# A change to a kernel

A Trainium2 kernel in raw Bass. Each change is traced through the code before it is run; then its result is given, and at the end why.

## The inputs

From the reference program:

~~~python
D_MODEL = 1024
BATCH = 1
SEQ = 256
DEPTH = 2
GRID_W = 64
CTX_LEN = 256
BLOCK = 128
WINDOW = 128
ROPE_THETA = 10000.0
A_HQ = 8
A_HKV = 2
A_HD = 64
B_H = 4
B_HD = 64
B_VD = 2 * B_HD
C_HQ = 8
C_HKV = 2
C_HD = 128
N_EXPERTS = 16
N_GROUPS = 4
EXPERTS_PER_GROUP = N_EXPERTS // N_GROUPS
TOP_K = 2
D_EXPERT = 512
N_EVEN = (DEPTH + 1) // 2
N_ODD = DEPTH // 2
ALPHA = (2 * DEPTH) ** 0.25
BETA = (8 * DEPTH) ** -0.25
LN_EPS = 1e-5
QK_EPS = 1e-6
SUBLN_EPS = 1e-5
EVEN_SPLITS = (A_HQ * A_HD, A_HKV * A_HD, A_HKV * A_HD, B_H * 2 * B_HD, B_H * 2 * B_HD, B_H * B_VD)
EVEN_IN = sum(EVEN_SPLITS)
EVEN_OUT = A_HQ * A_HD + B_H * B_VD
ODD_SPLITS = (C_HQ * C_HD, C_HKV * C_HD, C_HKV * C_HD)
ODD_IN = sum(ODD_SPLITS)
ODD_OUT = C_HQ * C_HD
DEPTH_2 = 4
N_MIXERS = 3
N_META = 16
NORM_EPS = 1e-6
FOX_HEADS = 16
FOX_HEAD_DIM = D_MODEL // FOX_HEADS
FOX_Q_BLOCK = 128
FOX_IN = 4 * D_MODEL + FOX_HEADS
GLA_HEADS = 4
GLA_DK = D_MODEL // 2 // GLA_HEADS
GLA_GATE_RANK = 16
def setup_inputs(seed=0):
    out = dict(first_inputs(seed))
    for name, value in second_inputs(seed + 1).items():
        if name != "x":
            out[name + "_2"] = value
    return out
def setup_inputs(seed=0):
    import zlib
    import numpy as np
    out = dict(_drawn_inputs(seed))
    spreads = {}
    factors = {'sink_logits': 8.0,
     'lam_k1': 8.0,
     'lam_q2': 5.041,
     'lam_k2': 6.836,
     'subln_g': 5.642,
     'q_norm_g': 8.0,
     'k_norm_g': 8.0,
     'fox_q_gain_2': 8.0,
     'fox_k_gain_2': 8.0,
     'gla_o_gain_2': 4.885,
     'gdn_o_gain_2': 7.314}
    for name, (base, spread) in spreads.items():
        noise = np.random.default_rng([zlib.crc32(name.encode()), seed]).standard_normal(out[name].shape)
        drawn = base * np.exp(spread * noise) if base else spread * noise
        out[name] = jnp.asarray(drawn.astype(out[name].dtype))
    for name, factor in factors.items():
        out[name] = (out[name] * factor).astype(out[name].dtype)
    return out
~~~

## The kernel

This version passes the check below. Parts that the changes do not touch are left out, as marked.

~~~python
from contextlib import ExitStack
import numpy as np
import concourse.bass as bass
from concourse import mybir
F32 = mybir.dt.float32
F32R = mybir.dt.float32r
U32 = mybir.dt.uint32
ACT = mybir.ActivationFunctionType
ALU = mybir.AluOpType
AX_X = mybir.AxisListType.X
P = 128
D = 1024
# ... lines 13 to 35 left out
LEVELS = 7
SMALL_COLS = [
    ("cond", KC * 2), ("b_mod", 96), ("ident", 128), ("ln_g", 32), ("ln_b", 32), ("norm_mix", 32), ("norm_ffn", 32),
# ... lines 39 to 44 left out
    ("levels", LEVELS * 128), ("group_rank", 4), ("expert_rank", 16), ("slots", P), ("entry", 16), ("eps", 6),
# ... lines 46 to 78 left out
def shape_constants():
    c = {}
    i = np.arange(P)
    c["ident"] = np.eye(P, dtype=np.float32)
# ... lines 83 to 95 left out
    c["levels"] = lv.reshape(P, LEVELS * P)
# ... lines 97 to 105 left out
    def mark(self, *name):
        self.n += 1
        self.numbers[name] = self.n
        return 1
    def at(self, *name):
        return self.numbers.get(name, 1)
class Core:
    def __init__(self, nc, ctx, dram, values):
# ... lines 114 to 117 left out
        self.X = self.sbuf("X", [P, KC, T1])
        with ExitStack() as scope:
            self.H = scope.enter_context(nc.sbuf_tensor("H", [P, KC, T1], F32))
# ... lines 121 to 133 left out
            self.room = scope.enter_context(nc.sbuf_tensor("room", [P, self.room_size], F32))
# ... lines 135 to 140 left out
        with ExitStack() as scope:
            def split(name, shape):
                return [scope.enter_context(nc.sbuf_tensor(f"{name}_{part}", shape, F32R)) for part in ("hi", "lo")]
# ... lines 144 to 146 left out
            self.AT = [scope.enter_context(nc.sbuf_tensor(f"act_T_{part}", [P, 2, P], F32R)) for part in ("hi", "lo")]
# ... lines 148 to 198 left out
        at, n = SMALL_AT[name]
        return self.small[0:rows, at:at + n]
    def carve(self, sizes, reserve=0):
        at, out = 0, {}
# ... lines 203 to 219 left out
        at = view.offset - self.room[:].offset
        n = view.shape[2]
        return [self.room_part[:, at + k * n + T.start:at + k * n + T.stop] for k in range(KC)]
    def mod(self, layer, part, k, stream):
        c = layer * 48 + part * 8 + k
# ... lines 225 to 252 left out
    def mark(self, *name):
        return self.count.mark(self.stage, *name)
    def at(self, *name):
        return self.count.at(self.stage, *name)
# ... lines 257 to 262 left out
        self.tensor_done, self.scalar_done, self.vector_done = (x.count.sem for x in (self.pe, self.act, self.dve))
# ... lines 264 to 278 left out
class ModSlots:
    PER_LAYER = 6 * D // WIDE
    SIDE = 4
    def __init__(self, core, first, n, at=None, banks=(4, 5, 7), turned=6):
# ... lines 283 to 334 left out
    def begin(self, dve):
# ... lines 336 to 338 left out
        dve.tensor_reduce(self.pick, c.s("ident").rearrange("p (g s) -> p s g", g=self.SIDE)[:, 0:2, :], AX_X, ALU.add)\
# ... lines 340 to 359 left out
class Modulation(Stage):
# ... lines 361 to 363 left out
    def sync(self, sp):
# ... lines 365 to 367 left out
        sp.dma_start(c.X[:], c.dram["xT"]).then_inc(c.x_in, 16)
# ... lines 369 to 381 left out
class Project(Stage):
# ... lines 383 to 441 left out
    def vector(self, dve):
        c, T = self.c, slice(self.t0, self.t1)
        def lower(s):
            hi, lo = self.slot_parts(s)
            for half in range(2):
                W = slice(half * SLOT // 2, (half + 1) * SLOT // 2)
                dve.wait_ge(c.hi_done, self.L0 + 2 * s + half + 1)
                dve.tensor_tensor(lo[:, W], c.ring[:, (self.g0 + s) % SLOTS, W], hi[:, W].bitcast(F32), ALU.subtract)\
# ... lines 450 to 453 left out
        for k in range(KC):
            dve.wait_ge(self.scalar_done, self.act.at("src", k))
            hi, lo = (p[k][:, T] for p in self.parts)
            dve.tensor_tensor(lo, self.src[:, k, T], hi.bitcast(F32), ALU.subtract)\
# ... lines 458 to 464 left out
def twice(dst):
    return lambda act, ps: act.activation(dst, ps.rearrange("p (g d) -> p g d", g=2).unsqueeze(2).to_broadcast(list(dst.shape)),
# ... lines 467 to 507 left out
    def __init__(self, core, items, eps, sq, rs, after=1.0, halves=None, mods=None):
        super().__init__(core)
        self.mods = mods
        self.after = after
        self.items, self.sq, self.rs = items, sq, rs
        at = min(range(len(EPS)), key=lambda j: abs(EPS[j] * after * after / eps - 1.0))
# ... lines 514 to 567 left out
class HeadRoots(Stage):
# ... lines 569 to 571 left out
        self.heads, self.gain, self.sq, self.root, self.column, self.after, self.mods = heads, gain, sq, root, column, after, mods
        at = min(range(len(EPS)), key=lambda j: abs(EPS[j] * after * after / eps - 1.0))
        self.eps = core.s("eps")[:, at:at + 1]
    def tensor(self, pe):
# ... lines 576 to 586 left out
        for h in range(self.HEADS):
            for q in range(self.SIDE):
                one = c.s("ident")[:, 32 * q + h:32 * q + h + 1].to_broadcast([P, P])
# ... lines 590 to 615 left out
class Attention(Stage):
    def __init__(self, core, items, p, s, pT, cols, mods=None, single=0):
# ... lines 618 to 684 left out
    def tensor(self, pe):
        c, N = self.c, len(self.items)
        ident = c.s("ident")
        for step in range(self.steps_through(3)):
# ... lines 689 to 712 left out
            for i in self.due(step, 2):
                it = self.items[i]
                for m, u in enumerate(self.buffers[i]):
# ... lines 716 to 718 left out
                    for b, (lo, n) in enumerate(self.blocks(it)):
                        tr = pe.transpose(c.ps[0:n, 4 + u, b * P:b * P + it["rows"]],
                                          self.p[0:it["rows"], self.home(i, m), lo:lo + n], ident[0:it["rows"], 0:it["rows"]])
# ... lines 722 to 860 left out
        for q, at in enumerate((384, 256)):
# ... lines 862 to 887 left out
class LayerNorm(Stage):
    MEAN, MEANS, SQUARES, ROOTS = 4, 5, 6, 7
    X_SCALAR = {True: (5, 6, 7), False: (0, 1, 2, 3, 4, 5)}
    def __init__(self, core, layer, which, streams, nxt, shift_to=None, mods=None):
# ... lines 892 to 896 left out
        self.layer, self.which, self.streams, self.nxt, self.shift_to = layer, which, streams, nxt, shift_to
# ... lines 898 to 907 left out
    def x_out(self, k):
        at = self.t0 if self.shift_to is None else self.shift_to
        return self.c.X[:, k, at:at + self.tn]
    def quarters(self):
        return [(q, self.t0 + q * self.w) for q in range(4)]
    def z(self, dve, k, y):
        c = self.c
        for st, s0 in self.streams:
            u = slice(s0, s0 + 256)
            ins = dve.scalar_tensor_tensor(c.ACC[:, k, u], y[:, s0 - self.t0:s0 - self.t0 + 256], self.gate(k, st), c.X[:, k, u],
# ... lines 918 to 929 left out
    def spread(self, pe, bank, rows):
        c = self.c
        for q, _ in self.quarters():
            mm = pe.matmul(c.ps[:, bank, q * self.w:(q + 1) * self.w], c.s("ident")[:, 32 * q:32 * q + 1].to_broadcast([P, P]), rows,
# ... lines 934 to 949 left out
    def tail_scalar(self, act):
# ... lines 951 to 977 left out
        if self.shift_to is not None:
            act.activation(c.X[:, :, 0:META], c.s("meta").rearrange("p (k t) -> p k t", k=KC), ACT.Copy)
    def columns_vector(self, dve):
        c = self.c
        if self.nxt:
            layer, part = self.nxt
            at, col = layer * 48 + part * 8, self.layer * 16 + self.which * 8
# ... lines 985 to 993 left out
    def tail_vector(self, dve):
# ... lines 995 to 998 left out
        for k in range(KC):
            dve.tensor_tensor(c.ACC[:, k, t], c.ACC[:, k, t], c.ps[:, self.MEANS, 0:self.tn], ALU.subtract)\
# ... lines 1001 to 1032 left out
class Router(Stage):
# ... lines 1034 to 1039 left out
    def ahead(self, dve):
        dve.tensor_reduce(self.m["side"], self.c.s("ident").rearrange("p (g h) -> p h g", g=4)[:, 0:16, :], AX_X, ALU.add)\
# ... lines 1042 to 1046 left out
    def tensor(self, pe):
        c, nt, ln = self.c, self.nt, self.behind
        at = SMALL_AT["w_router"][0]
# ... lines 1050 to 1055 left out
        def turn(b):
# ... lines 1057 to 1059 left out
            for k in range(4):
                tr = pe.transpose(c.ps[:, 5 + b % 3, k * P:(k + 1) * P],
                                  c.H[:, 4 * half + k, self.t0 + t * P:self.t0 + (t + 1) * P], c.s("ident"))
# ... lines 1063 to 1085 left out
        for t in range(nt):
            tr = pe.transpose(c.ps[0:16, 1, t * P:(t + 1) * P], self.m["g"][:, t, :], c.s("ident"))
# ... lines 1088 to 1108 left out
    def vector(self, dve):
# ... lines 1110 to 1117 left out
        bias = c.s("b_router").unsqueeze(1).to_broadcast([P, nt, 16])
# ... lines 1119 to 1131 left out
        mxb4 = mx.unsqueeze(2).to_broadcast([P, nt, 4])
        mxb16 = mx.unsqueeze(2).to_broadcast([P, nt, 16])
        step(dve.reduce_max(mx, gv, AX_X))
        step(dve.tensor_tensor(g2v, gv, mxb4, ALU.is_ge))
        step(dve.tensor_tensor(g2v, g2v, c.s("group_rank").unsqueeze(1).to_broadcast([P, nt, 4]), ALU.mult))
        step(dve.reduce_max(mx, g2v, AX_X))
        step(dve.tensor_tensor(g2v, g2v, mxb4, ALU.is_ge))
        member = g2.unsqueeze(2).to_broadcast([P, nt * 4, 4])
        step(dve.tensor_tensor(v, v, member, ALU.mult))
        step(dve.tensor_scalar(g3, g2, -1.0, BIG, ALU.add, ALU.mult))
        step(dve.tensor_tensor(v, v, g3.unsqueeze(2).to_broadcast([P, nt * 4, 4]), ALU.add))
        rank = c.s("expert_rank").unsqueeze(1).to_broadcast([P, nt, 16])
# ... lines 1144 to 1163 left out
        for j in range(2):
            for w in range(2):
                dve.tensor_tensor(words[:, :, j, w, :], picks[j], entry[:, :, j, w].unsqueeze(2).to_broadcast([P, nt, 16]), ALU.mult)
# ... lines 1167 to 1188 left out
class FeedForward(Stage):
    def __init__(self, core, t0, tn, groups, gate, up, down, gates=0):
# ... lines 1191 to 1225 left out
    def at(v, i, per_round):
        return v if i is None else v + i * per_round
# ... lines 1228 to 1253 left out
    def tensor(self, pe):
# ... lines 1255 to 1257 left out
        X = slice(0, tn)
# ... lines 1259 to 1262 left out
        def wide(kind, n, i=None):
            wh, wl = split_slot(kind, n, i, KC)
            for u in range(2):
# ... lines 1266 to 1272 left out
                for k in range(KC):
                    if n == 0 and kind == "G" and u == 0:
                        pe.wait_ge(self.vector_done, self.dve.at("H", k))
                    pe.matmul(out, wh[:, k, M], Hh[:, k, X], start=(k == 0), stop=False)
                    pe.matmul(out, wh[:, k, M], Hl[:, k, X], start=False, stop=False)
                    mm = pe.matmul(out, wl[:, k, M], Hh[:, k, X], start=False, stop=(k == KC - 1))
                mm.then_inc(c.mm_done, 1)
        def down(n, i=None):
            wh, wl = split_slot("D", n, i, 2)
            pe.wait_ge(c.gated_done, self.at(self.a0 + 2 * n + 2, i, 4))
            for j in range(KC):
# ... lines 1284 to 1286 left out
                for k in range(2):
                    ah, al = (a[:, 2 * (n % 2) + k, X] for a in (Ah, Al))
# ... lines 1289 to 1304 left out
    def scalar(self, act):
# ... lines 1306 to 1321 left out
        def gate_row(n, i=None):
# ... lines 1323 to 1327 left out
            row = c.dram["routes"][bass.ds(e, 1), 0:tn].to_broadcast([P, tn])
# ... lines 1329 to 1355 left out
    def vector(self, dve):
        c, tn = self.c, self.tn
        Ah, Al = c.AS
        def lower(kind, n, i=None, halves=(0, 1)):
            p = self.pos(kind, n)
            for half in halves:
# ... lines 1362 to 1364 left out
                dve.tensor_tensor(lo, c.ring[:, (self.g0 + p) % SLOTS, C], hi.bitcast(F32), ALU.subtract)\
                   .then_inc(c.lo_done, 1)
        def gated(n, i=None):
# ... lines 1368 to 1384 left out
            for u in range(2):
                dve.wait_ge(c.mul_done, product(self.ops - 1, u))
                hi = Ah[:, 2 * (n % 2) + u, 0:tn].bitcast(F32)
                dve.tensor_tensor(Al[:, 2 * (n % 2) + u, 0:tn], c.stat[:, u, 0:tn], hi, ALU.subtract)\
# ... lines 1389 to 1395 left out
        for k in range(KC):
            dve.wait_ge(self.scalar_done, self.act.at("H", k))
            dve.tensor_tensor(c.HS[1][:, k, 0:tn], c.H[:, k, self.t0:self.t0 + tn], c.HS[0][:, k, 0:tn].bitcast(F32),
                              ALU.subtract).then_inc(self.vector_done, self.dve.mark("H", k))
# ... lines 1400 to 1424 left out
class Experts(FeedForward):
# ... lines 1426 to 1502 left out
    def gathered_tensor(self, pe):
        c, N = self.c, self.N
        at = self.at
# ... lines 1506 to 1527 left out
        def rows(e, half, i=None):
# ... lines 1529 to 1532 left out
            for k in range(4):
                f = 4 * half + k
                tr = pe.transpose(c.ps[:, self.row_bank(e, half), k * P:(k + 1) * P], c.slot_tokens[:, e % 2, f * P:(f + 1) * P], c.s("ident"))
            tr.then_inc(self.rows_turned, 1)
        def turn(n, i=None):
# ... lines 1538 to 1540 left out
            for u in range(2):
                tr = pe.transpose(c.ps[:, 6, u * P:(u + 1) * P], c.stat[0:C, n % 2, u * P:(u + 1) * P], c.s("ident"))
# ... lines 1543 to 1584 left out
        for t in range(self.nt):
            pe.wait_ge(self.picks_added, t + 1)
            for half in range(2):
                for k in range(4):
                    f = 4 * half + k
                    tr = pe.transpose(c.ps[:, 2 * t + half, k * P:(k + 1) * P], c.token_out[:, 0, t, f * P:(f + 1) * P], c.s("ident"))
                tr.then_inc(self.out_turned, 1)
    def gathered_scalar(self, act):
        c, N, nt, at = self.c, self.N, self.nt, self.at
# ... lines 1594 to 1668 left out
    def gathered_vector(self, dve):
        c, N, nt, at = self.c, self.N, self.nt, self.at
        C = CAPACITY
        def lower(kind, n, i=None):
            p = self.pos(kind, n)
            for half in range(2):
# ... lines 1675 to 1677 left out
                dve.tensor_tensor(lo, c.ring[:, (self.g0 + p) % SLOTS, W], hi.bitcast(F32), ALU.subtract)\
                   .then_inc(c.lo_done, 1)
        def xlo(e, half, i=None):
            dve.wait_ge(self.xe_hi, at(2 * e + half + 1, i, 4))
            hi, lo = (x[:, e % 2, 4 * half:4 * half + 4, :] for x in self.Xe)
            dve.tensor_tensor(lo, c.ps[:, self.row_bank(e, half), :].rearrange("p (k s) -> p k s", k=4), hi.bitcast(F32), ALU.subtract)\
# ... lines 1684 to 1691 left out
        def alo(n, i=None):
            dve.wait_ge(self.ahi_done, at(n + 1, i, 4))
            dve.tensor_tensor(self.aT[1], c.ps[:, 6, 0:WIDE].rearrange("p (k s) -> p k s", k=2), self.aT[0].bitcast(F32), ALU.subtract)\
# ... lines 1695 to 1732 left out
class Normed(Stage):
# ... lines 1734 to 1737 left out
    def split_scalar(self, act):
        c = self.c
        for k in range(KC):
            if self.ready:
                self.ready(act, k)
            act.activation(self.parts[0][k], c.X[:, k, self.T], ACT.Copy, scale=self.gain[:, k:k + 1])\
               .then_inc(self.scalar_done, self.act.mark("hi", k))
            act.activation(self.sq[k], c.X[:, k, self.T], ACT.Square).then_inc(self.scalar_done, self.act.mark("sq", k))
    def split_vector(self, dve):
        for k in range(KC):
            hi, lo = (p[k] for p in self.parts)
            dve.wait_ge(self.scalar_done, self.act.at("hi", k))
            dve.scalar_tensor_tensor(lo, self.c.X[:, k, self.T], self.gain[:, k:k + 1], hi.bitcast(F32), ALU.mult, ALU.subtract)\
# ... lines 1751 to 1776 left out
class Stream:
# ... lines 1778 to 1797 left out
    def lower(self, dve, s, halves=(0, 1)):
        c = self.c
        hi, lo = self.slot_parts(s)
        for half in halves:
            W = slice(half * SLOT // 2, (half + 1) * SLOT // 2)
            dve.wait_ge(c.hi_done, self.L0 + 2 * s + half + 1)
            dve.tensor_tensor(lo[:, W], c.ring[:, (self.g0 + s) % SLOTS, W], hi[:, W].bitcast(F32), ALU.subtract)\
# ... lines 1805 to 1847 left out
class OutNorm(Stream, LayerNorm):
    def __init__(self, core, src, parts, sources, layer, streams, nxt, attention=None):
# ... lines 1850 to 1875 left out
    def split_lo(self, dve, k):
        t = slice(self.t0, self.t0 + self.tn)
        dve.wait_ge(self.scalar_done, self.act.at("hi", k))
        dve.tensor_tensor(self.parts[1][k][:, t], self.src[:, k, t], self.parts[0][k][:, t].bitcast(F32), ALU.subtract)\
# ... lines 1880 to 1900 left out
class NormProject(Stream, Normed):
    def __init__(self, core, gain, sources, items, sq, behind=None, zero=()):
# ... lines 1903 to 1912 left out
    def tensor(self, pe):
        c = self.c
        for i in range(len(self.items)):
# ... lines 1916 to 1920 left out
            if i == 3:
                pe.wait_ge(self.vector_done, self.dve.at("root"))
                for t, (t0, tn) in enumerate(TILES2):
                    mm = pe.matmul(c.ps[0:tn, 5, t:t + 1], self.rs[:, t0:t0 + tn], c.s("ident")[:, 0:1], start=True, stop=True)
# ... lines 1925 to 1969 left out
class FoxProject(NormProject):
# ... lines 1971 to 1979 left out
    def beside_tensor(self, pe, i):
        c, m = self.c, self.m
        n = self.turns.get(i + 2)
        if n is not None:
            pe.wait_ge(self.scalar_done, self.act.at("head square", n))
            if n >= 2:
                pe.wait_ge(self.scalar_done, self.act.at("head root", n - 2))
            pe.matmul(c.ps[:, 6 + n % 2, 0:self.heads[n][0].shape[1]], c.s("ones64"), self.squares[n % 4][:, 0:self.heads[n][0].shape[1]],
                      start=True, stop=True).then_inc(self.tensor_done, self.pe.mark("head sum", n))
        if i == 21:
            for k in range(KC):
                g = k % self.SIDE
                mm = pe.matmul(c.ps[32 * g:32 * g + 32, self.ROOT_BANK, 0:T2], self.wf[:, 16 * k:16 * k + 32], c.X[:, k, 0:T2],
# ... lines 1993 to 2010 left out
    def beside_scalar(self, act, i):
        c, m = self.c, self.m
        n = self.turns.get(i + 3)
        if n is not None:
            x = self.heads[n][0]
            act.wait_ge(*self.moved(n))
            if n >= 4:
                act.wait_ge(self.tensor_done, self.pe.at("head sum", n - 4))
            act.activation(self.squares[n % 4][:, 0:x.shape[1]], x, ACT.Square).then_inc(self.scalar_done, self.act.mark("head square", n))
        n = self.turns.get(i + 1)
        if n is not None:
            tn = self.heads[n][0].shape[1]
            act.wait_ge(self.tensor_done, self.pe.at("head sum", n))
            if n >= 4:
                act.wait_ge(self.vector_done, self.dve.at("head", n - 4))
            scale = self.heads[n][3]
            act.activation(self.roots[n % 4][:, 0:tn], c.ps[:, 6 + n % 2, 0:tn], ACT.Sqrt, bias=self.heads[n][4],
                           scale=1.0 / (64 * scale ** 2)).then_inc(self.scalar_done, self.act.mark("head root", n))
# ... lines 2029 to 2044 left out
    def beside_vector(self, dve, i):
        c, m = self.c, self.m
        if i == 2:
            dve.tensor_reduce(m["pick"], c.s("ident").rearrange("p (g h) -> p h g", g=self.SIDE)[:, 0:16, :], AX_X, ALU.add)\
               .then_inc(self.vector_done, self.dve.mark("pick"))
        n = self.turns.get(i)
        if n is not None:
# ... lines 2052 to 2054 left out
            dve.wait_ge(self.scalar_done, self.act.at("head root", n))
            dve.reciprocal(root, root).then_inc(self.vector_done, self.dve.mark("head root", n))
            dve.wait_ge(self.vector_done, self.dve.at("head root", n))
# ... lines 2058 to 2063 left out
            ins.then_inc(self.vector_done, self.dve.mark("head", n))
# ... lines 2065 to 2074 left out
        if i == 26:
            for t, (t0, tn) in enumerate(TILES2):
                dve.wait_ge(self.scalar_done, self.act.at("log", t))
                dve.scalar_tensor_tensor(m["lf"][0:tn, t, :], m["z"][0:tn, t, :], 0.0, m["w"][0:tn, t, :], ALU.min, ALU.subtract)\
                   .then_inc(self.vector_done, self.dve.mark("log", t))
class AddProject(Stream, Stage):
    def __init__(self, core, src, factor, sources, first, attention=None, spare=None):
# ... lines 2082 to 2095 left out
    def adder(self, k, T):
        return lambda dve, ps: dve.tensor_tensor(self.c.X[:, k, T], self.c.X[:, k, T], ps, ALU.add)
# ... lines 2098 to 2113 left out
    def split_lo(self, dve, k):
        dve.wait_ge(self.scalar_done, self.act.at("hi", k))
        dve.tensor_tensor(self.parts[1][k], self.src[k], self.parts[0][k].bitcast(F32), ALU.subtract)\
# ... lines 2117 to 2138 left out
class SwiGlu(Normed):
# ... lines 2140 to 2144 left out
        room = core.room_part
# ... lines 2146 to 2186 left out
    def at(v, i, per_round):
        return v if i is None else v + i * per_round
# ... lines 2189 to 2309 left out
    def lower(self, dve, kind, n, i=None, halves=(0, 1)):
        c, p = self.c, self.pos(kind, n)
        for half in halves:
# ... lines 2313 to 2315 left out
            dve.tensor_tensor(lo, c.ring[:, (self.g0 + p) % SLOTS, C], hi.bitcast(F32), ALU.subtract)\
# ... lines 2317 to 2319 left out
    def vector(self, dve):
# ... lines 2321 to 2328 left out
        def gated(n, i=None):
# ... lines 2330 to 2342 left out
            for u in range(2):
                done(2, u)
                dve.tensor_tensor(self.A[1][2 * (n % 2) + u], self.gates[u], self.A[0][2 * (n % 2) + u].bitcast(F32), ALU.subtract)\
                   .then_inc(c.gated_done, 1)
        def add(n, js, i=None):
            for j in js:
                dve.wait_ge(c.mm_done, self.at(self.result("D", n) + j + 1, i, 24))
                dve.wait_ge(c.add_done, self.at(self.d0 + 8 * (n - 1) + j + 1, i, 16))
                dve.tensor_tensor(c.X[:, j, T], c.X[:, j, T], c.ps[:, 4 + j % 4, 0:tn], ALU.add).then_inc(c.add_done, 1)
# ... lines 2352 to 2388 left out
class EvenProject(Stream, Stage):
# ... lines 2390 to 2409 left out
    def scalar(self, act):
# ... lines 2411 to 2413 left out
        for k in range(KC):
            for st, t0 in ((0, 0), (1, CTX)):
                ins = act.activation(self.parts[0][k][:, t0:t0 + 256], c.X[:, k, t0:t0 + 256], ACT.Identity,
# ... lines 2417 to 2422 left out
    def modulated(self, eng, k):
        c = self.c
        for st, t0 in ((0, 0), (1, CTX)):
            ins = eng.tensor_scalar(c.H[:, k, t0:t0 + 256], c.X[:, k, t0:t0 + 256], c.mod(0, 1, k, st), c.mod(0, 0, k, st),
                                    ALU.mult, ALU.add)
        return ins
    def vector(self, dve):
# ... lines 2430 to 2433 left out
        for k in range(KC):
# ... lines 2435 to 2440 left out
            dve.tensor_tensor(self.parts[1][k], c.H[:, k, :], self.parts[0][k].bitcast(F32), ALU.subtract)\
# ... lines 2442 to 2449 left out
        for layer, w in enumerate((fox[:, 0], gla, gdn, fox[:, 1])):
            gain = c.s("norm_mix")[:, layer * KC:(layer + 1) * KC].unsqueeze(2).to_broadcast([P, KC, 16])
# ... lines 2452 to 2459 left out
class EvenHeads(Stage):
# ... lines 2461 to 2490 left out
    def vector(self, dve):
# ... lines 2492 to 2511 left out
        dve.tensor_tensor(self.lam[:, 2:3], self.lam[:, 1:2], self.lam[:, 0:1], ALU.subtract)\
# ... lines 2513 to 2522 left out
class Store(Stage):
# ... lines 2524 to 2527 left out
    def sync(self, sp):
        c = self.c
        for k in range(KC):
            self.behind.added(sp, k)
            sp.dma_start(c.dram["outT"][k * P:(k + 1) * P, :], c.X[:, k, META:T2]).then_inc(c.stored, 16)
        sp.wait_ge(c.stored, 16 * KC)
class GlaProject(NormProject):
# ... lines 2535 to 2570 left out
    def beside_tensor(self, pe, i):
        c, m = self.c, self.m
        if i == 0:
            at = SMALL_AT["gla_wa"][0]
            for k in range(KC):
                g = k % 4
                mm = pe.matmul(c.ps[32 * g:32 * g + 32, self.LOW_RANK, 0:T2], c.small[:, at + 16 * k:at + 16 * k + 32],
                               c.X[:, k, 0:T2], start=(k < 4), stop=(k >= 4))
# ... lines 2579 to 2596 left out
        if i == 19:
            pe.wait_ge(self.vector_done, self.dve.at("kept", 4))
            pe.wait_ge(self.vector_done, self.dve.at("rest"))
            for t in range(2):
                t0, tn = TILES2[t]
                for h in range(4):
                    tr = pe.transpose(c.ps[0:tn, 4 + t, h * P:(h + 1) * P], m["KE"][:, h, t0:t0 + tn], c.s("ident"))
# ... lines 2604 to 2635 left out
        if i == 27:
            pe.wait_ge(self.vector_done, self.dve.at("head root"))
            for h in range(4):
                mm = pe.matmul(self.spread(h), c.s("ident")[:, 32 * h:32 * h + 1].to_broadcast([P, P]), m["hr"], start=True, stop=True)
# ... lines 2640 to 2642 left out
    def beside_scalar(self, act, i):
# ... lines 2644 to 2693 left out
        if i == 26:
            act.wait_ge(self.tensor_done, self.pe.at("squares"))
            act.activation(m["hr"], c.ps[:, self.SUMS, 0:T2], ACT.Sqrt, bias=c.s("eps")[:, 3:4], scale=1.0 / 256)\
               .then_inc(self.scalar_done, self.act.mark("head root"))
    def beside_vector(self, dve, i):
# ... lines 2699 to 2702 left out
        if i == 2:
# ... lines 2704 to 2708 left out
            levels = c.s("levels").rearrange("p (l t) -> p l t", l=LEVELS)
            for g in range(4):
                R = slice(32 * g, 32 * g + 32)
                dve.tensor_copy(m["masks"][R, 0, :], c.s("ident")[R, R])
                ins = dve.tensor_copy(m["masks"][R, 1:6, :], levels[R, 0:5, R])
# ... lines 2714 to 2717 left out
        if i == 7:
            dve.wait_ge(self.scalar_done, self.act.at("ln"))
            dve.scalar_tensor_tensor(m["g"], m["b"], 0.0, m["e"], ALU.min, ALU.subtract).then_inc(self.vector_done, self.dve.mark("g"))
# ... lines 2721 to 2726 left out
        if l is not None and l >= 0:
# ... lines 2728 to 2730 left out
            if l <= 3:
                ins = dve.tensor_tensor(e, b, b[:, :, half - 1:half].to_broadcast(list(e.shape)), ALU.subtract)
            else:
                ins = dve.tensor_tensor(e, b, b[:, :, :, half - 1:half].to_broadcast(list(e.shape)), ALU.subtract)
# ... lines 2735 to 2745 left out
        if l is not None and l <= 4:
# ... lines 2747 to 2754 left out
            ins = dve.copy_predicated(m["D"], mask.unsqueeze(1).to_broadcast([P, 8, 32]), bank[:, 0:256].rearrange("p (u t) -> p u t", u=8))
            if l <= 3:
                ins = dve.copy_predicated(m["A0"][0:META], mask[0:META, 0:META].unsqueeze(1).to_broadcast([META, 4, META]),
                                          bank[0:META, 256:256 + 4 * META].rearrange("p (h t) -> p h t", h=4))
            ins.then_inc(self.vector_done, self.dve.mark("kept", l))
        if i == 17:
            for t in range(2):
                t0, tn = TILES2[t]
                b = m["b"][:, :, t0:t0 + tn]
                ins = dve.tensor_tensor(m["KE"][:, :, t0:t0 + tn], b[:, :, tn - 1:tn].to_broadcast([P, 4, tn]), b, ALU.subtract)
# ... lines 2765 to 2773 left out
            dve.tensor_copy(m["S"][0].rearrange("p (a n) -> p a n", a=2), c.ps[:, 6:8, :]).then_inc(self.vector_done, self.dve.mark("state", 0))
# ... lines 2775 to 2778 left out
                ins = dve.scalar_tensor_tensor(m["S"][1][:, H], m["S"][0][:, H], m["ebl"][:, h:h + 1],
                                               c.ps[:, 4 + h // 2, 256 * (h % 2):256 * (h % 2) + 256], ALU.mult, ALU.add)
            ins.then_inc(self.vector_done, self.dve.mark("state", 1))
        for u in self.GATED.get(i, ()):
            if i == 27 and u == 6:
                dve.wait_ge(self.scalar_done, self.act.at("head root"))
                dve.reciprocal(m["hr"], m["hr"]).then_inc(self.vector_done, self.dve.mark("head root"))
# ... lines 2786 to 2789 left out
class GdnProject(NormProject):
# ... lines 2791 to 2810 left out
    def spread_in(self, act, dst, row, n, sem):
        rows = self.spread[row:row + n, :].rearrange("h t -> (h t)").unsqueeze(0).to_broadcast([P, n * T2])
        act.dma_start(dst, rows).then_inc(sem, 16)
    def tap(self, j, u):
        at = (u + 8) % 16 if u < 16 else u
# ... lines 2816 to 2818 left out
    def beside_tensor(self, pe, i):
        c, m = self.c, self.m
        if i == 4:
            at = SMALL_AT["gdn_wab"][0]
            for k in range(KC):
                g = k % self.SIDE
                mm = pe.matmul(c.ps[32 * g:32 * g + 32, self.LOGITS, 0:T2], c.small[:, at + 16 * k:at + 16 * k + 32],
                               c.X[:, k, 0:T2], start=(k < self.SIDE), stop=(k >= KC - self.SIDE))
# ... lines 2827 to 2835 left out
        if i == 13:
            pe.wait_ge(self.vector_done, self.dve.at("g", 2))
            for t, (t0, tn) in enumerate(TILES2):
# ... lines 2839 to 2841 left out
                mm = pe.matmul(c.ps[0:8, self.TURNED, 96 + t0:96 + t0 + tn], m["beta"][0:tn, t, :], c.s("ident")[0:tn, 0:tn],
# ... lines 2843 to 2899 left out
        for j, at in enumerate((12, 20)):
# ... lines 2901 to 2925 left out
    def beside_vector(self, dve, i):
        c, m = self.c, self.m
        if i == 2:
            dve.tensor_reduce(m["pick"], c.s("ident").rearrange("p (g h) -> p h g", g=self.SIDE)[:, 0:16, :], AX_X, ALU.add)\
# ... lines 2930 to 2946 left out
                dve.scalar_tensor_tensor(m["a"][0:tn, t, :], m["a"][0:tn, t, :], 0.0, m["w"][0:tn, t, :], ALU.max, ALU.add)\
                   .then_inc(self.vector_done, self.dve.mark("softplus", t))
            for t, (t0, tn) in enumerate(TILES2):
                dve.wait_ge(self.vector_done, self.dve.at("softplus", t))
                dve.scalar_tensor_tensor(m["g"][0:tn, t, :], m["a"][0:tn, t, :], -1.0, m["alog"][0:tn, :], ALU.mult, ALU.mult)\
                   .then_inc(self.vector_done, self.dve.mark("g", t))
        if i % 2 == 0 and 2 <= i <= 24:
            for j in range(1, 4):
                for u in (i - 2, i - 1):
                    t = self.tmp[u % 4]
                    if j == 1:
                        dve.wait_ge(self.scalar_done, self.act.at("tap", u))
                    else:
                        dve.wait_ge(self.vector_done, self.dve.at("tap", u, j - 1))
                    dve.scalar_tensor_tensor(t, self.chunk(u)[:, j:j + T2], self.tap(j, u), t, ALU.mult, ALU.add)\
                       .then_inc(self.vector_done, self.dve.mark("tap", u, j))
        for j, at in enumerate((13, 21)):
            if i == at:
                dve.wait_ge(self.scalar_done, self.act.at("root", j))
                dve.reciprocal(self.roots[j], self.roots[j]).then_inc(self.vector_done, self.dve.mark("root", j))
        for half, heads in enumerate(self.PARTS):
            H = slice(heads.start, heads.stop)
            for j, x, at, scale in ((0, "k", 18, 1.0), (1, "q", 26, P ** -0.5)):
                if i == at + half:
                    v = m[x.upper()][:, H, 3:3 + T2]
                    dve.wait_ge(c.norms_in, 16 * (j + 1))
                    dve.scalar_tensor_tensor(v, v, scale, self.norms[:, H, :], ALU.mult, ALU.mult)\
                       .then_inc(self.vector_done, self.dve.mark(x, half))
            if i == 22 + half:
                dve.wait_ge(c.betas_in, 32)
                dve.wait_ge(self.vector_done, self.dve.at("k", half))
                dve.wait_ge(self.tensor_done, self.pe.at("squares", 1))
                n = (4, 3)[half]
                dve.tensor_tensor(m["KB"][:, 4 * half:4 * half + n, :], m["K"][:, 4 * half:4 * half + n, 3:3 + T2],
                                        self.betas[:, 4 * half:4 * half + n, :], ALU.mult)
                if half:
                    dve.wait_ge(c.gates_in, 16)
                    dve.tensor_tensor(m["KB"][:, 7, :], m["K"][:, 7, 3:3 + T2], self.beta7, ALU.mult)
class GdnChunk(Stage):
    GROUPS = (range(0, 4), range(4, 8))
    def __init__(self, core, m, t):
        super().__init__(core)
        self.m, self.t = m, t
        self.t0, self.tn = TILES2[t]
        self.levels = (self.tn - 1).bit_length()
        self.last = t == 2
    def psv(self, bank, n=None):
        return self.c.ps[0:self.tn, bank:bank + 2, :].rearrange("p a (h t) -> p (a h) t", h=4)[:, :, 0:n or self.tn]
    def psg(self, bank, g, n=None, rows=None):
        return self.c.ps[0:rows or self.tn, bank + g, :].rearrange("p (h t) -> p h t", h=4)[:, :, 0:n or self.tn]
    def head(self, bank, h, n=None):
        return self.c.ps[0:self.tn, bank + h // 4, (h % 4) * P:(h % 4) * P + (n or self.tn)]
    def tensor(self, pe):
        c, m, t0, n = self.c, self.m, self.t0, self.tn
        T, T3 = slice(t0, t0 + n), slice(3 + t0, 3 + t0 + n)
        for h in range(8):
            pe.matmul(self.head(0, h), m["K"][:, h, T3], m["KB"][:, h, T], start=True, stop=True)
            mm = pe.matmul(self.head(2, h), m["K"][:, h, T3], m["Q"][:, h, T3], start=True, stop=True)
        mm.then_inc(self.tensor_done, self.pe.mark("kk"))
        for h in range(8):
            pe.transpose(self.head(4, h, P), m["K"][:, h, T3], c.s("ident"))
            mm = pe.transpose(self.head(6, h, P), m["V"][:, h, T3], c.s("ident"))
        mm.then_inc(self.tensor_done, self.pe.mark("turned"))
        pe.wait_ge(self.vector_done, self.dve.at("part", 0))
        for g, heads in enumerate(self.GROUPS):
            for h in heads:
                mm = pe.matmul(self.head(0, h), m["BT"][0:n, 0, h, 0:n], c.s("ident")[0:n, 0:n], start=True, stop=True)
            mm.then_inc(self.tensor_done, self.pe.mark("BX", 0, g))
        pe.wait_ge(self.scalar_done, self.act.at("vb"))
        if self.t > 0:
            for h in range(8):
                mm = pe.matmul(self.head(6, h, P), m["KBE"][:, h, T], m["S"][:, h, :], start=True, stop=True)
            mm.then_inc(self.tensor_done, self.pe.mark("kS"))
        for l in range(1, self.levels):
            pe.wait_ge(self.vector_done, self.dve.at("part", l))
            for g, heads in enumerate(self.GROUPS):
                pe.wait_ge(self.vector_done, self.dve.at("X", l - 1, g))
                for h in heads:
                    mm = pe.matmul(self.head(0, h), m["BT"][0:n, l % 2, h, 0:n], m["Xm"][0:n, h, 0:n], start=True, stop=True)
                mm.then_inc(self.tensor_done, self.pe.mark("BX", l, g))
# ... lines 3027 to 3033 stand in the diff
            pe.wait_ge(self.vector_done, self.dve.at("X", self.levels - 1, g))
            for h in heads:
                mm = pe.matmul(self.head(2, h, P), m["XT"][0:n, h, 0:n], m["VB"][0:n, h, :], start=True, stop=True)
            mm.then_inc(self.tensor_done, self.pe.mark("vnew", g))
        for g, heads in enumerate(self.GROUPS):
            pe.wait_ge(self.scalar_done, self.act.at("vnew", g))
            for h in heads:
                if self.t > 0:
                    pe.matmul(self.out(h), m["S"][:, h, :], m["QE"][:, h, T], start=True, stop=False)
                mm = pe.matmul(self.out(h), m["VN"][0:n, h, :], m["AT"][0:n, h, 0:n], start=(self.t == 0), stop=True)
            mm.then_inc(self.tensor_done, self.pe.mark("o", g))
            if self.t < 2:
                for h in heads:
                    mm = pe.matmul(c.ps[:, h // 4, (h % 4) * P:(h % 4 + 1) * P], m["KD"][0:n, h, :], m["VN"][0:n, h, :],
                                   start=True, stop=True)
                mm.then_inc(self.tensor_done, self.pe.mark("kv", g))
        if self.last:
            pe.wait_ge(self.vector_done, self.dve.at("column"))
            for h in range(8):
                g, r = h % 4, h // 4
                pe.wait_ge(self.scalar_done, self.act.at("square", r))
                mm = pe.matmul(c.ps[32 * g:32 * g + 32, 0, 0:T2], m["column"][:, 31 - r:63 - r], m["SQ"][:, h, :],
                               start=(r == 0), stop=(r == 1))
            mm.then_inc(self.tensor_done, self.pe.mark("sums"))
            pe.wait_ge(self.vector_done, self.dve.at("root"))
            for h in range(8):
                row = 32 * (h % 4) + h // 4
                pe.matmul(self.spread(h), c.s("ident")[:, row:row + 1].to_broadcast([P, P]), m["root"], start=True, stop=True)
    def spread(self, h):
        return self.c.ps[:, h, 0:T2]
    def out(self, h):
        return self.c.ps[:, 6 + h // 4, (h % 4) * P:(h % 4) * P + self.tn]
    def vector(self, dve):
        c, m, t0, n = self.c, self.m, self.t0, self.tn
        T = slice(t0, t0 + n)
        dve.tensor_tensor(m["bl"][0:n, :], m["BB"][0:n, :, t0 + n - 1], m["b"][0:n, self.t, :], ALU.subtract).then_inc(self.vector_done, self.dve.mark("bl"))
        for h in range(8):
            dve.tensor_scalar(m["U"][0:n, h, 0:n], m["BB"][0:n, h, T], m["b"][0:n, self.t, h:h + 1], 0.0,
                                         ALU.subtract, ALU.min).then_inc(self.vector_done, self.dve.mark("diff", h))
        dve.wait_ge(self.scalar_done, self.act.at("decay"))
        dve.wait_ge(self.tensor_done, self.pe.at("kk"))
        LT, AT, U = m["LT"][0:n, :, 0:n], m["AT"][0:n, :, 0:n], m["U"][0:n, :, 0:n]
        X, XT, BT = m["Xm"][0:n, :, 0:n], m["XT"][0:n, :, 0:n], m["BT"][0:n, :, :, 0:n]
        levels = c.s("levels").rearrange("p (l t) -> p l t", l=LEVELS)
        ident = c.s("ident")[0:n, 0:n].unsqueeze(1)
        def part(l):
            mask = levels[0:n, l, 0:n].unsqueeze(1).to_broadcast([n, 8, n])
            dve.tensor_tensor(BT[:, l % 2], LT, mask, ALU.mult).then_inc(self.vector_done, self.dve.mark("part", l))
        dve.tensor_tensor(LT, self.psv(0), U, ALU.mult).then_inc(self.vector_done, self.dve.mark("LT"))
        dve.wait_ge(self.vector_done, self.dve.at("LT"))
        part(0)
# ... lines 3085 to 3096 stand in the diff
        dve.wait_ge(self.vector_done, self.dve.at("AT0"))
        dve.tensor_tensor(AT, AT, c.s("upto")[0:n, 0:n].unsqueeze(1).to_broadcast([n, 8, n]), ALU.mult)
        if self.last:
            dve.memset(m["column"], 0.0).then_inc(self.vector_done, self.dve.mark("zeros"))
# ... lines 3101 to 3106 stand in the diff
                H = slice(2 * (l - 2), min(2 * (l - 1), 8))
                if l <= 5:
                    o = m["OT"][:, H, 0:t0]
                    dve.scalar_tensor_tensor(o, o, c.s("gdn_og"), m["G"][:, H, 0:t0], ALU.mult, ALU.mult)
            if self.t == 0:
                if l == 1:
                    dve.wait_ge(self.scalar_done, self.act.at("eb"))
                later = slice(n, T2)
                for h in range(8 * (l - 1) // (self.levels - 1), 8 * l // (self.levels - 1)):
                    dve.tensor_tensor(m["QE"][:, h, later], m["Q"][:, h, 3 + n:3 + T2], m["EB"][:, h, later], ALU.mult)
                    dve.tensor_tensor(m["KBE"][:, h, later], m["KB"][:, h, later], m["EB"][:, h, later], ALU.mult)
            for g in range(2):
# ... lines 3119 to 3128 stand in the diff
                dve.wait_ge(self.scalar_done, self.act.at("square", g))
                dve.scalar_tensor_tensor(m["OT"][:, H, t0:t0 + n], self.psg(6, g, n, P), c.s("gdn_og"), m["G"][:, H, t0:t0 + n],
                                         ALU.mult, ALU.mult)
            if self.t == 0:
                dve.wait_ge(self.tensor_done, self.pe.at("kv", g))
                dve.tensor_copy(m["S"][:, 4 * g:4 * g + 4, :], self.psg(0, g, P, P))
            if self.t == 1:
                dve.wait_ge(self.tensor_done, self.pe.at("kv", g))
                for h in heads:
                    dve.scalar_tensor_tensor(m["S"][:, h, :], m["S"][:, h, :], m["EB"][:, h, t0 + n - 1:t0 + n],
                                             self.psg(0, g, P, P)[:, h % 4, :], ALU.mult, ALU.add)
        if self.last:
            dve.wait_ge(self.scalar_done, self.act.at("root"))
            dve.reciprocal(m["root"], m["root"]).then_inc(self.vector_done, self.dve.mark("root"))
    def scalar(self, act):
        c, m, t0, n = self.c, self.m, self.t0, self.tn
        U = m["U"][0:n, :, 0:n]
        if self.t == 0:
            act.activation(m["EB"], m["BB"], ACT.Exp).then_inc(self.scalar_done, self.act.mark("eb"))
        act.wait_ge(self.vector_done, self.dve.at("bl"))
        act.activation(m["bl"][0:n, :], m["bl"][0:n, :], ACT.Exp).then_inc(self.scalar_done, self.act.mark("bl"))
        act.wait_ge(self.vector_done, self.dve.at("diff", 7))
        act.activation(U, U, ACT.Exp).then_inc(self.scalar_done, self.act.mark("decay"))
        act.wait_ge(self.tensor_done, self.pe.at("turned"))
        act.wait_ge(self.scalar_done, self.act.at("bl"))
        for h in range(8):
            ins = act.activation(m["VB"][0:n, h, :], self.head(6, h, P), ACT.Copy, scale=m["beta"][0:n, self.t, h:h + 1])
        for h in range(8):
            ins = act.activation(m["KD"][0:n, h, :], self.head(4, h, P), ACT.Copy, scale=m["bl"][0:n, h:h + 1])
        ins.then_inc(self.scalar_done, self.act.mark("vb"))
        if self.last:
            act.activation(m["SQ"][:, :, 0:t0], m["OT"][:, :, 0:t0], ACT.Square).then_inc(self.scalar_done, self.act.mark("squares before"))
        for l in range(1, self.levels):
            for g in range(2):
                H = slice(4 * g, 4 * g + 4)
                act.wait_ge(self.tensor_done, self.pe.at("BX", l, g))
                if l == 1:
                    act.wait_ge(self.vector_done, self.dve.at("AT0"))
                else:
                    act.wait_ge(self.tensor_done, self.pe.at("XBX", l - 1, g))
                act.activation(U[:, H], self.psg(0, g), ACT.Copy).then_inc(self.scalar_done, self.act.mark("BX", l, g))
        for g in range(2):
            H = slice(4 * g, 4 * g + 4)
            act.wait_ge(self.tensor_done, self.pe.at("vnew", g))
            act.activation(m["VN"][0:n, H, :], self.psg(2, g, P), ACT.Copy).then_inc(self.scalar_done, self.act.mark("vnew", g))
        for g in range(2):
            H = slice(4 * g, 4 * g + 4)
            act.wait_ge(self.tensor_done, self.pe.at("o", g))
            if self.last:
                act.activation(m["SQ"][:, H, t0:t0 + n], self.psg(6, g, n, P), ACT.Square).then_inc(self.scalar_done, self.act.mark("square", g))
            else:
                act.activation(m["OT"][:, H, t0:t0 + n], self.psg(6, g, n, P), ACT.Copy)
        if self.last:
            act.wait_ge(self.tensor_done, self.pe.at("sums"))
            act.activation(m["root"], c.ps[:, 0, 0:T2], ACT.Sqrt, bias=m["eps"], scale=1.0 / P)\
               .then_inc(self.scalar_done, self.act.mark("root"))
def first_stack(c):
    d = c.dram
    modulation = Modulation(c)
    yield modulation
    m = c.carve({"QK": (13, 512), "KZ": (4, 512), "V": (4, 768), "OT": (8, 512), "p": (6, 513),
                 "pT": (2, 512), "col": (6, 8), "lam": (4,), "sinks": (8,), "wide": (2, 512)})
    QK, KZ, V, OT = m["QK"], m["KZ"], m["V"], m["OT"]
    KZB = c.ACC
    spare = c.H[:].rearrange("p k t -> p (k t)")
    wide = m["wide"]
    m["s"] = spare[:, 0:6 * 513].rearrange("p (b k) -> p b k", b=6)
    w = d["w_in_even"]
    items = feature_items(QK, [0, 1], 0, T1, scale=64 ** -0.5)
    items.append((2, "feature", 0, P, 0, T1, move_to(QK[:, 4, :])))
    for t, (t0, tn) in enumerate(TILES1):
        items.append((2, "token", P, P, t0, tn, twice(V[:, t, 0:256].rearrange("p (g o d) -> p g o d", g=2, o=2))))
    items += feature_items(QK, [3, 4], 0, T1, first=5, scale=64 ** -0.5)
    items += feature_items(QK, [5, 6], 0, T1, first=9)
    items += token_items(V, [7, 8], TILES1, at=256)
    yield EvenProject(c, modulation, [columns(w, s * WIDE) for s in range(9)], items)
    yield EvenHeads(c, QK, KZ, KZB, m["lam"], m["s"], ModSlots(c, 8, 8))
    items = []
    halves = [slice(64 * o, 64 * o + 64) for o in range(2)]
    for h in range(0, 8, 2):
# ... lines 3209 to 3303 left out
def fox(c, j, layer, behind, first=0):
# ... lines 3305 to 3317 left out
    at = 16 * KC * j
# ... lines 3319 to 3328 left out
    for h in range(0, 16, 2):
        pair = slice((h // 2) * P, (h // 2 + 1) * P)
        for t, (t0, tn) in enumerate(TILES2):
# ... lines 3332 to 3334 left out
            items.append(dict(
                rows=P, keys=keys, heads=2,
                maps=[[(Q[R, h // 2, t0:t0 + P], KZ[h + o][R, 0:keys]),
                       (c.s("ident")[R, 64 * o + h + o:64 * o + h + o + 1].to_broadcast([64, P]), m["CT"][R, 0:keys])]
# ... lines 3339 to 3342 left out
        if h % 4 == 0 and first == 0:
            four = range(h, h + 4)
            items.append(dict(
                rows=P, keys=META, maps=[[]],
                quad=[[(Q[:, n // 2, 0:32], KZ[n][:, 0:META]), (c.s("ident")[:, n:n + 1].to_broadcast([P, 32]), m["CT"][:, 0:META])]
# ... lines 3348 to 3363 left out
    at = 2 * quarter
# ... lines 3365 to 3376 left out
def gdn(c, layer, behind):
# ... lines 3378 to 3383 left out
    m["Xm"], m["LT"], m["XT"] = (x[:, :, T2:T2 + P] for x in (c.X, c.H, c.ACC))
    m["VB"], m["KD"], m["U"], m["AT"] = (c.ext[:, j] for j in range(4))
    m["VN"], m["BT"] = m["VB"], c.ext[:, 4:6]
# ... lines 3387 to 3398 left out
    at = min(range(len(EPS)), key=lambda j: abs(EPS[j] / NORM_EPS - 1.0))
# ... lines 3400 to 3412 left out
def build(nc, dram, values, limit=None):
    with ExitStack() as ctx:
        core = Core(nc, ctx, dram, values)
# ... lines 3416 to 3421 left out
        def run(eng, part, early=None):
            for n, stage in enumerate(stages):
# ... lines 3424 to 3427 left out
                part(stage, eng)
# ... lines 3429 to 3510 left out
~~~

## The check

Each version is built for the chip and then run in the instruction-level simulator with its race detector on. The run must end, and the outputs must be finite and agree with the reference within bounds. A version can fail by a data race, a semaphore race, a deadlock, NaN or inf, wrong values, a read of memory that it has not written, or a refusal by the build. The simulator fills memory that was never written with NaN and refuses most reads of bytes that still belong to an earlier tile.

## Change 1, to the kernel above

~~~diff
--- before.py
+++ after.py
@@ -3027,7 +3027,8 @@
             for g, heads in enumerate(self.GROUPS):
                 pe.wait_ge(self.scalar_done, self.act.at("BX", l, g))
                 for h in heads:
-                    pe.matmul(self.head(2, h), m["XT"][0:n, h, 0:n], m["U"][0:n, h, 0:n], start=True, stop=True)
+                    if l + 1 < self.levels:
+                        pe.matmul(self.head(2, h), m["XT"][0:n, h, 0:n], m["U"][0:n, h, 0:n], start=True, stop=True)
                     mm = pe.matmul(self.head(4, h), m["U"][0:n, h, 0:n], m["XT"][0:n, h, 0:n], start=True, stop=True)
                 mm.then_inc(self.tensor_done, self.pe.mark("XBX", l, g))
         for g, heads in enumerate(self.GROUPS):
@@ -3085,12 +3086,12 @@
         dve.tensor_tensor(AT, self.psv(2), U, ALU.mult).then_inc(self.vector_done, self.dve.mark("AT0"))
         dve.wait_ge(self.vector_done, self.dve.at("part", 0))
         dve.tensor_tensor(XT, ident.to_broadcast([n, 8, n]), BT[:, 0], ALU.subtract)
+        part(1)
         for g in range(2):
             H = slice(4 * g, 4 * g + 4)
             dve.wait_ge(self.tensor_done, self.pe.at("BX", 0, g))
             dve.tensor_tensor(X[:, H], ident.to_broadcast([n, 4, n]), self.psg(0, g), ALU.subtract)\
                .then_inc(self.vector_done, self.dve.mark("X", 0, g))
-        part(1)
         if self.t > 0:
             dve.wait_ge(self.tensor_done, self.pe.at("kS"))
             dve.tensor_tensor(m["VB"][0:n, :, :], m["VB"][0:n, :, :], self.psv(6, P), ALU.subtract).then_inc(self.vector_done, self.dve.mark("r"))
@@ -3101,6 +3102,8 @@
             dve.wait_ge(self.vector_done, self.dve.at("zeros"))
             dve.memset(m["column"][:, 31:32], 1.0).then_inc(self.vector_done, self.dve.mark("column"))
         for l in range(1, self.levels):
+            if l + 1 < self.levels:
+                part(l + 1)
             if self.last and l >= 2:
                 if l == 2:
                     dve.wait_ge(self.scalar_done, self.act.at("squares before"))
@@ -3119,10 +3122,9 @@
                 H = slice(4 * g, 4 * g + 4)
                 dve.wait_ge(self.tensor_done, self.pe.at("XBX", l, g))
                 dve.wait_ge(self.vector_done, self.dve.at("X", l - 1, g))
-                dve.tensor_tensor(X[:, H], X[:, H], self.psg(2, g), ALU.subtract)
+                if l + 1 < self.levels:
+                    dve.tensor_tensor(X[:, H], X[:, H], self.psg(2, g), ALU.subtract)
                 dve.tensor_tensor(XT[:, H], XT[:, H], self.psg(4, g), ALU.subtract).then_inc(self.vector_done, self.dve.mark("X", l, g))
-                if g == 0 and l + 1 < self.levels:
-                    part(l + 1)
         for g, heads in enumerate(self.GROUPS):
             if self.last:
                 H = slice(4 * g, 4 * g + 4)
~~~

### Trace

1. Hunks in order.
 - Tensor, level loop: the matmul `self.head(2, h)` (banks 2-3) from XT and U is issued only when `l + 1 < self.levels`; the one into banks 4-5 stays, with its `XBX` increment.
 - Vector, before the loop: `part(1)` moves from after the X level-0 loop to before it. It writes `BT[:, 1]`, reads LT, and marks `part,1`.
 - Vector, loop top: `part(l + 1)` is issued at the start of level l, writing `BT[:, (l+1) % 2]`.
 - Vector, loop end: the X update reading banks 2-3 is skipped at the last level; the `part(l + 1)` after g == 0 is removed.

2. Level counts: `levels = (tn - 1).bit_length()`. T2 and META suggest tiles of 16 and 128 tokens; META = 16 gives 4 levels, 128 gives 7, matching `LEVELS = 7`. `part` at most reaches index levels-1 = 6, within the mask table.

3. BT slots. Slot 0 holds part 0, 2, 4, 6; slot 1 holds part 1, 3, 5. Readers on the tensor queue: level 0 matmuls read `m["BT"][0:n, 0, h, 0:n]` and increment `BX,0,g`; level l reads `l % 2` and increments `BX,l,g`. XT initialisation reads `BT[:, 0]` on Vector.

4. Does moved `part(1)` overwrite anything live? Slot 1 was last read within this chunk by nobody; in the previous chunk by its odd levels, the last being 3 (4 levels) or 5 (7 levels). The previous chunk's Vector work waited on `XBX` of every level, which follows Scalar's `BX,l,g`, which follows those matmuls. So that reuse is ordered. LT was complete at `dve.wait_ge(self.vector_done, self.dve.at("LT"))`.

5. Does `part(2)` at the top of l = 1 overwrite slot 0 while level 0 is reading? The matmuls of level 0 finish with `BX,0,g`, g = 0 and 1. Vector waited for both in the X level-0 loop before reaching the level loop. XT's Vector read of `BT[:, 0]` lies several instructions earlier on the same strict FIFO, and it is a read before a write. Slot 0 is free.

6. `part(3)` at the top of l = 2 writes slot 1. Level 1 reads slot 1 and ends with `BX,1,0` and `BX,1,1`. At the end of l = 1 Vector waited on `XBX,1,0` and `XBX,1,1`. Tensor issues `XBX,1,1` after `act.at("BX", 1, 1)`, which Scalar marks after waiting `BX,1,1`. Both groups of level 1 are thus complete. Formerly the write came after only g = 0's `XBX`; the new place is later, hence stricter. Middle trip l = 4: part 5 writes slot 1, level 3 done by `XBX,3,1`. Last: l = 5 issues part 6 and l = 6 issues none.

7. Can it deadlock? Level l on Tensor waits `part,l` and `X,l-1,g`. Part l is issued at the top of Vector's l-1, before any wait on `XBX,l-1`. For l = 1, `part(1)` sits before the `BX,0` waits, which need only `part,0`. No cycle appears. The Vector waits between for `squares before` or `eb` were already on that path, and part now precedes them.

8. Semaphore counts: `mark` assigns numbers by code order on Vector, and `at` looks them up. `part,1` now precedes `X,0,0`; `part,l+1` precedes `X,l,0`. Does a waiter relying on numbers in order lose anything? Tensor waits both `part,l` and `X,l-1,g` explicitly, and each value is its own. All increments come from Vector, so the counter stays single-engine. Marks are not lost: the removed X update had no `then_inc`.

9. Did the old numbering cover some other read? XT at l = 1 is read by Vector: the g loop waits `X,l-1,g`, which is numbered after the XT initialisation and after part 1, so the XT write is covered through in-order completion of that later instruction. Tensor's XT read for `XBX,1,g` follows its own `X,0,g` wait. `AT0` and `kS` waits are untouched.

10. Does anybody read the final X? `vnew` uses `m["XT"]` and VB; Xm is read only as BX's moving operand at level l from X of l-1. After level levels-1 no printed line reads it. The last `X` mark sits on the XT instruction, and `vnew` waits for that.

11. Banks 2-3 after skipping: `vnew` writes `self.head(2, h, P)` with `start=True` on every head, so no stale reading. The earlier readers of banks 2-3 are the X update at levels-2, sitting before `X,levels-2,g`, which Tensor waited for. At the last level the `vnew` write follows `X,levels-1,g`, later still. Bank 2 is read per group, bank 3 by g = 1; g = 0's `vnew` writes bank 2 only.

12. The `mm` carrying the increment is the bank 4-5 matmul in every trip, so `mm` is always bound freshly. Operands and shapes are unchanged.

13. Finding: no fault. The riskiest access is `part(l + 1)` at the loop top rewriting the BT slot level l-1 read; `dve.wait_ge(self.tensor_done, self.pe.at("XBX", l, g))` of the preceding trip, both groups, closes it. A pass is forecast.

Verdict before the run: it passes the check (chance of passing: 93 in 100).

### Result

The version failed with a data race.

~~~text
RaceCondition: Single-core race (core 0)
WRITE(room) without proper synchronization with prior op READ(room) which is DVE instruction #2486, but this WRITE is only synchronized with DVE instructions through #2485.
Prior Instruction I-28966 : DVE TensorTensor wait:S[GdnChunk_vector]>=11 out=[dt.float32@ACC_set+272:[[4096, 16], [512, 8], [1, 16]]] in=[dt.float32@small_set+112:[[5200, 16], [0, 8], [1, 16]], dt.float32@room_set+20096:[[22144, 16], [128, 8], [1, 16]]] op=AluOpType.subtract 
Current Instruction I-28974 : DVE TensorTensor out=[dt.float32@room_set+20096:[[22144, 16], [128, 8], [1, 16]]] in=[dt.float32@H_set+272:[[4096, 16], [512, 8], [1, 16]], dt.float32@small_set+4390:[[5200, 16], [0, 8], [1, 16]]] op=AluOpType.mult  update:S[GdnChunk_vector]++1
~~~

## Trying a fix

The READ, #2486, is the XT initialisation: it waits for 11, the number of `part,0` (bl 1, diffs 2-9, LT 10), and reads `BT[:, 0]` in room. The WRITE is `part(2)` at the top of l = 1, multiplying LT in H by a mask into the same bytes. Sixteen rows mean the first tile. The last Vector wait before the write is for `AT0`, number 12, so it covers only #2485. Step 5 takes queue order for completion. Before, the g = 0 wait for `X,0,0` preceded `part(2)`; hoisting `part(l + 1)` lost it. One repair is a wait on a Vector mark after XT. `part,1`, number 13, is the first; waiting for `part,l` keeps the hoist. Later trips already have `X,l-2,g` behind the older `part(l - 1)` write, and `part(1)` itself follows the `part,0` wait.

~~~diff
--- before.py
+++ after.py
@@ -3104,4 +3104,5 @@
         for l in range(1, self.levels):
             if l + 1 < self.levels:
+                dve.wait_ge(self.vector_done, self.dve.at("part", l))
                 part(l + 1)
             if self.last and l >= 2:
~~~

At l = 1 the wait for `part,1` also covers the earlier XT read, so `part(2)` is ordered after it in every tile. The awaited increment is always issued earlier on Vector, so no cycle arises, and no mark moves. Tensor's reads of each BT slot stay ordered by the `BX,0,g` and `XBX` waits. The skipped last X update leaves no printed reader. A second race hidden by the first, in left-out lines, is the remaining risk. Chance of passing: 93 in 100.

The patched version passed the check.

The run confirms that a Vector wait reaching past XT's read closes the reported race and that no other check fails; the patched version was not run on a chip. It cures the fault with more order than needed. From l = 2 on no wait was missing, yet `part(l + 1)` now also waits for `part,l`. In the last tile the `zeros` wait already covered XT. The hoist stays whole.

## Why change 1 failed

The rule is the race detector's, as its message shows: a same-engine pair on Vector needs a wait or an explicit drain that reaches the earlier instruction. Before the change the wait for `X,l-1,g` did this, since that mark is issued after the XT initialisation, which has no increment of its own. The `BX,0,g` waits carry nothing past `part,0`, because Tensor had waited only for that.

On a chip, harm is unlikely (not run): several Vector instructions lie between, on a strict FIFO. The Trainium skill's VectorE page measures stale read-after-write, removed by one intervening op; it does not settle write-after-read.

The trace in hindsight. Step 5 met the right pair and closed it wrongly: "XT's Vector read of `BT[:, 0]` lies several instructions earlier on the same strict FIFO, and it is a read before a write." It took issue order on Vector as proof of completion. The code hinted otherwise: the kernel waits on Vector's own semaphore before it reads what Vector has just written, as with `at("LT")` and `at("AT0")`.

Step 9 found the wait that mattered, `X,l-1,g`, and noted that it is numbered after XT's initialisation. It applied that only to the XT data, not to the slot that XT's instruction reads.

Step 13 closes the slot by the `XBX` waits of "the preceding trip"; trip l = 1 has none. Step 7 treated the earlier issue only as a deadlock question. The Tensor-side checks in steps 5 and 6 hold. Step 6 is wrong, though, that "the new place is later, hence stricter": `part(3)` formerly came after the `XBX,2,0` wait inside trip l = 2, and at the top of that trip it comes earlier, with fewer waits before it. Step 10 leaves out one reader of Xm, Vector's own X update; it is skipped at the last level, so the conclusion there stands.

To carry over. When a Vector write into a reused buffer is moved ahead of a wait, list every earlier reader and writer of that slot, those on Vector included, and find for each a wait whose count covers it, or for Vector's own an explicit drain; program order on Vector's queue does not satisfy this race detector.
